# A change to a kernel

A Trainium2 kernel in Tile. Each change is traced through the code before it is run; then its result is given, and at the end why.

## The inputs

From the reference program:

~~~python
D_MODEL = 1024
BATCH = 1
SEQ = 128
DEPTH = 2
DEC_BATCH = 1
DEC_SEQ = 1024
PAST_LEN = 256
F32 = jnp.float32
GRID_W = 64
N_HEADS = 8
N_KV = 2
HEAD_DIM = 64
Q_GROUP = N_HEADS // N_KV
ATT_WIDTH = N_HEADS * HEAD_DIM
KV_WIDTH = N_KV * HEAD_DIM
ROPE_AXIS_DIM = HEAD_DIM // 2
ROPE_THETA = 10000.0
Q_BLOCK = 128
SC_WIDTH = D_MODEL - ATT_WIDTH
CONV_WIDTH = 3
C_HEADS = 8
C_DK = D_MODEL // C_HEADS
C_DV = D_MODEL // C_HEADS
C_WIDTH = C_HEADS * C_DK
CHUNK = 32
D_FF = 2816
N_ATTN_LAYERS = (DEPTH + 1) // 2
N_REC_LAYERS = DEPTH // 2
EVEN_IN_WIDTH = ATT_WIDTH + 2 * KV_WIDTH + 3 * SC_WIDTH
EVEN_SPLITS = (ATT_WIDTH, ATT_WIDTH + KV_WIDTH, ATT_WIDTH + 2 * KV_WIDTH,
               ATT_WIDTH + 2 * KV_WIDTH + SC_WIDTH, ATT_WIDTH + 2 * KV_WIDTH + 2 * SC_WIDTH)
ALPHA = (2 * DEPTH) ** 0.25
BETA = (8 * DEPTH) ** -0.25
EPS = 1e-6
kernel_name = 'hybrid_diffusion_prefix_trunk_step'
_drawn_inputs = setup_inputs
def setup_inputs(seed: int = 0) -> dict:
    key = jax.random.key(seed)
    ks = jax.random.split(key, 25)
    def nrm(idx, shape, scale):
        return jax.random.normal(ks[idx], shape, F32) * scale
    d_in = D_MODEL ** -0.5
    return {
        'x_prompt': nrm(0, (BATCH, SEQ, D_MODEL), 1.0),
        'x_sample': nrm(1, (DEC_BATCH, DEC_SEQ, D_MODEL), 1.0),
        'cache_k': nrm(2, (DEC_BATCH, N_ATTN_LAYERS, PAST_LEN, N_KV, HEAD_DIM), 1.0),
        'cache_v': nrm(3, (DEC_BATCH, N_ATTN_LAYERS, PAST_LEN, N_KV, HEAD_DIM), 1.0),
        'state_hgrn': nrm(4, (DEC_BATCH, N_REC_LAYERS, 2, C_HEADS, C_DK, C_DV), 0.5),
        'c': nrm(5, (DEC_BATCH, D_MODEL), 1.0),
        'c_ctx': nrm(6, (D_MODEL,), 1.0),
        'w_mod': nrm(7, (DEPTH, D_MODEL, 6 * D_MODEL), 0.5 * d_in),
        'b_mod': nrm(8, (DEPTH, 6 * D_MODEL), 0.02),
        'ln1_g': 1.0 + nrm(9, (DEPTH, D_MODEL), 0.02),
        'ln1_b': nrm(10, (DEPTH, D_MODEL), 0.02),
        'ln2_g': 1.0 + nrm(11, (DEPTH, D_MODEL), 0.02),
        'ln2_b': nrm(12, (DEPTH, D_MODEL), 0.02),
        'attn_w_in': nrm(13, (N_ATTN_LAYERS, D_MODEL, EVEN_IN_WIDTH), d_in),
        'attn_q_gain': 1.0 + nrm(14, (N_ATTN_LAYERS, HEAD_DIM), 0.02),
        'attn_k_gain': 1.0 + nrm(15, (N_ATTN_LAYERS, HEAD_DIM), 0.02),
        'sconv_w': nrm(16, (N_ATTN_LAYERS, CONV_WIDTH, SC_WIDTH), CONV_WIDTH ** -0.5),
        'attn_w_out': nrm(17, (N_ATTN_LAYERS, ATT_WIDTH + SC_WIDTH, D_MODEL), (ATT_WIDTH + SC_WIDTH) ** -0.5 * BETA),
        'hgrn_w_in': nrm(18, (N_REC_LAYERS, D_MODEL, 5 * C_WIDTH), d_in),
        'hgrn_lb_logits': nrm(19, (DEPTH, 2, C_WIDTH), 0.5),
        'hgrn_norm_g': 1.0 + nrm(20, (N_REC_LAYERS, C_DV), 0.02),
        'hgrn_w_out': nrm(21, (N_REC_LAYERS, C_WIDTH, D_MODEL), C_WIDTH ** -0.5 * BETA),
        'ffn_w_up': nrm(22, (DEPTH, D_MODEL, 2 * D_FF), d_in),
        'ffn_conv_w': nrm(23, (DEPTH, CONV_WIDTH, 2 * D_FF), CONV_WIDTH ** -0.5),
        'ffn_w_down': nrm(24, (DEPTH, D_FF, D_MODEL), D_FF ** -0.5 * BETA),
    }
def setup_inputs(seed=0):
    import zlib
    import numpy as np
    out = dict(_drawn_inputs(seed))
    spreads = {}
    factors = {'cache_k': 8.0,
     'cache_v': 8.0,
     'state_hgrn': 8.0,
     'attn_q_gain': 8.0,
     'attn_k_gain': 9.023,
     'hgrn_norm_g': 48.764}
    for name, (base, spread) in spreads.items():
        noise = np.random.default_rng([zlib.crc32(name.encode()), seed]).standard_normal(out[name].shape)
        drawn = base * np.exp(spread * noise) if base else spread * noise
        out[name] = jnp.asarray(drawn.astype(out[name].dtype))
    for name, factor in factors.items():
        out[name] = (out[name] * factor).astype(out[name].dtype)
    return out
~~~

## The kernel

This version passes the check below. Parts that the changes do not touch are left out, as marked.

~~~python
from contextlib import ExitStack
import numpy as np
import concourse.bass as bass
import concourse.tile as tile
from concourse import mybir
from concourse.masks import make_identity
F32 = mybir.dt.float32
F32R = mybir.dt.float32r
U8 = mybir.dt.uint8
I32 = mybir.dt.int32
AF = mybir.ActivationFunctionType
ALU = mybir.AluOpType
ET = mybir.EngineType
ALL = {ET.PE, ET.Activation, ET.Pool, ET.DVE, ET.SP}
AX = mybir.AxisListType
PSUM = bass.MemoryType.PSUM
P = 128
D = 1024
KT = 8
NT = 9
NTOK = 1152
FF = 2816
NF = 22
DEPTH = 2
ALPHA = float((2 * DEPTH) ** 0.25)
EPS = 1e-6
GRID_W = 64
HD = 64
PW = 1160
# ... lines 30 to 35 stand in the diff
    [(1, 768, 770, 384)],
]
FGROUPS = [[0, 1], [2, 3, 4, 5], [6, 7, 8, 9], [10, 11, 12, 13], [14, 15, 16, 17], [18, 19, 20, 21]]
def r32(ap):
    return ap.bitcast(F32)
def oidx(t):
    return 0 if t == 0 else 129 + 128 * (t - 1)
def hsegs(c, padded):
    return [(cond, h0 if padded else y0, n) for cond, y0, h0, n in GSEG[c]]
FILL = {"arrays": 2, "level": 4, "state": 2, "out": 4}
EARLY = 3
class Halves:
    def __init__(self, halves):
        self.halves = halves
    def ks(self, k, kk, c0, n):
        return self.halves[k // 4][:, k % 4:k % 4 + kk, c0:c0 + n]
    def k(self, k, c0, n):
        return self.halves[k // 4][:, k % 4, c0:c0 + n]
def build(tc, ins, outs, consts):
    nc = tc.nc
    ctx = ExitStack()
    mm = nc.tensor.matmul
    cst = ctx.enter_context(tc.tile_pool(name="cst", reuse_waits="tile", bufs=1))
    wp = ctx.enter_context(tc.tile_pool(name="wp", reuse_waits="tile", bufs=1))
    hp = ctx.enter_context(tc.tile_pool(name="hp", reuse_waits="tile", bufs=1))
    dp = ctx.enter_context(tc.tile_pool(name="dp", bufs=1, space=bass.MemoryType.DRAM))
    def mm3(ps, l, r, start, stop):
        mm(ps, l[0], r[0], start=start, stop=False)
        mm(ps, l[0], r[1], start=False, stop=False)
        mm(ps, l[1], r[0], start=False, stop=stop)
    def wraw(src, a, b, ring=None):
        pool, bufs = ring or (wp, 2)
        raw = pool.tile([P, 1024], F32, tag="wraw", bufs=bufs, name="wraw")
        nc.sync.dma_start(raw[:, :a * b].rearrange("p (a b) -> p a b", b=b), src)
        return raw, a, b
    def wsplit(raw, a, b, ring=None, eng=None):
        n = a * b
        pool, bufs = ring or (wp, 3)
        hi = pool.tile([P, 1024], F32R, tag="whi", bufs=bufs, name="whi")
        lo = pool.tile([P, 1024], F32R, tag="wlo", bufs=bufs, name="wlo")
        nc.scalar.activation(hi[:, :n], raw[:, :n], AF.Copy)
        (eng or nc.gpsimd).tensor_tensor(lo[:, :n], raw[:, :n], r32(hi[:, :n]), op=ALU.subtract)
        return (hi[:, :n].rearrange("p (a b) -> p a b", b=b),
                lo[:, :n].rearrange("p (a b) -> p a b", b=b))
    def wload(src, a, b, ring=None, eng=None):
        return wsplit(*wraw(src, a, b), ring, eng)
    def wcols(w, c0, n=P):
        return w[:, c0:c0 + n].rearrange("(k p) f -> p k f", p=P)
# ... lines 84 to 95 left out
    fcw = cst.tile([P, 264], F32, name="fcw")
    sil = cst.tile([P, 2, KT], F32, name="sil")
    mods = cst.tile([P, 2, 2, 48], F32, name="mods")
    s1 = cst.tile([P, 2, KT], F32, name="s1")
    hgb = cst.tile([P, 2, 2, 2, 2, KT], F32, name="hgb")
    lbc = cst.tile([P, 2, 16], F32, name="lbc")
    gd = [[dp.tile([2, D], F32, name=f"gd{l}{a}") for a in range(2)] for l in range(2)]
    def mod_col(l, cond, j, k):
        return mods[:, l, cond, j * KT + k:j * KT + k + 1]
    def mod_chunk(l, f0, psp, tag):
# ... lines 106 to 109 left out
        pending.append(finish)
    def mod_pieces(l, f0, psp, tag):
        wm = ins["w_mod"][l].rearrange("(k p) f -> p k f", p=P)
        raws = {}
        def load(a):
            raws[a] = accp.tile([P, 1024], F32, tag="mraw", bufs=2, name="mraw")
            nc.sync.dma_start(raws[a].rearrange("p (a b) -> p a b", b=512), wm[:, 2 * a:2 * a + 2, f0:f0 + 512])
        def compute(a):
            if a == 0:
                raws["acc"] = accp.tile([P, 2, 512], F32, tag="macc", bufs=mbufs, name="macc")
            acc, raw = raws["acc"], raws.pop(a)
# ... lines 121 to 128 left out
        def finish():
            c0 = f0 // P
# ... lines 131 to 140 left out
    def mod_finish(keep=0):
        while len(pending) > keep:
            pending.pop(0)()
    def gate_store(l, j):
        for cond in range(2):
            nc.sync.dma_start(gd[l][j // 3][cond].rearrange("(k p) -> p k", p=P), mods[:, l, cond, j * KT:(j + 1) * KT])
# ... lines 147 to 149 left out
    def new_h(padded=True):
        hT = tuple(Halves([hp.tile([P, 4, PW], F32R, tag=f"h{q}{a}", name=f"h{q}{a}") for a in range(2)])
# ... lines 152 to 167 left out
    def ln_stats(z, small, two=False):
        st = small.tile([P, 2, 6], F32, tag="bst", bufs=3, name="bst")
        mv = small.tile([P, 4], F32, tag="bmv", bufs=3, name="bmv")
        for hf in range(2):
# ... lines 172 to 183 left out
        nc.vector.scalar_tensor_tensor(z, p2, 1.0, z if other is None else other, op0=ALU.mult, op1=ALU.add,
                                       accum_out=mv[:, 0:1])
        nc.vector.tensor_scalar(mv[:, 1:2], mv[:, 0:1], -1.0 / D, None, op0=ALU.mult)
        nc.scalar.activation(p2 if junk is None else junk, z, AF.Square, bias=mv[:, 1:2], accum_out=mv[:, 2:3])
# ... lines 188 to 193 left out
    def affine_rows(pool, l, i):
        gb = pool.tile([P, 2, D], F32, tag="gb", name="gb")
        for a, name in enumerate(("ln2_g", "ln2_b") if i else ("ln1_g", "ln1_b")):
            nc.sync.dma_start(gb[:, a, :], ins[name][l].partition_broadcast(P))
        return gb
# ... lines 199 to 201 left out
    def ln_affine(xn, gb, out, dst, eng=None):
# ... lines 203 to 206 left out
    def ln_out(c, xns, l, i, bank, tmp, hT, segs, ks=range(0, KT, 2)):
        for k0 in ks:
            t2 = tmp()[:, :768].rearrange("p (a b) -> p a b", b=384)
# ... lines 210 to 224 left out
            for cond, h0, n in segs:
                hi = hT[0].ks(k0, 2, h0, n)
                lo = hT[1].ks(k0, 2, h0, n)
# ... lines 228 to 231 left out
    pu = qk.enter_context(tc.tile_pool(name="puA", reuse_waits="tile", bufs=1, space=PSUM))
    w_in = ins["attn_w_in"][0]
    hT = new_h()
    def bank(name):
        return pd.tile([P, 512], F32, tag="d", name=name)
    with ExitStack() as st:
        pd = st.enter_context(tc.tile_pool(name="pdS", reuse_waits="tile", bufs=5, space=PSUM))
        sp = st.enter_context(tc.tile_pool(name="sp", reuse_waits="tile", bufs=1))
# ... lines 240 to 249 left out
        ps = bank("psA")
# ... lines 251 to 259 left out
        def load_x(q):
            cols = slice(q * 256, (q + 1) * 256)
            xq.append(sp.tile([P, NT, 256], F32, tag="xq", bufs=3, name="xq"))
# ... lines 263 to 266 left out
        def modulation(b):
            parts = []
            for a in range(2):
                raw = sp.tile([P, 4, 2, P], F32, tag="mr", bufs=6, name="mr")
                for j in range(2):
                    nc.sync.dma_start(raw[:, :, j, :], wm[:, 4 * a:4 * a + 4, j, b * P:(b + 1) * P])
                hi = sp.tile([P, 4, 256], F32R, tag="mhi", bufs=4, name="mhi")
# ... lines 274 to 295 left out
            ht = sp.tile([P, NTOK], F32, tag="ht", bufs=2, name="ht")
# ... lines 297 to 327 left out
        ps = bank("psB")
        nc.tensor.transpose(ps[:, 0:P], rB, ident)
        nc.vector.tensor_copy(colB, ps[:, 0:P])
        ps = bank("psC")
# ... lines 332 to 349 left out
    av = ap.enter_context(tc.tile_pool(name="av", reuse_waits="tile", bufs=1))
# ... lines 351 to 358 left out
        ps = pu.tile([P, 3, 512], F32, tag="u", name="psu")
# ... lines 360 to 365 left out
    with ExitStack() as st:
        wk = st.enter_context(tc.tile_pool(name="wk", reuse_waits="tile", bufs=1))
        st.enter_context(qk)
        pus = [st.enter_context(tc.tile_pool(name="puA2", reuse_waits="tile", bufs=1, space=PSUM)), pu]
        pd = st.enter_context(tc.tile_pool(name="pdA", reuse_waits="tile", bufs=2, space=PSUM))
        def work(shape, tag, bufs=2):
# ... lines 372 to 381 left out
        for a, src in enumerate(("cache_k", "cache_v")):
# ... lines 383 to 472 left out
    sp_ = ap.enter_context(tc.tile_pool(name="scp", reuse_waits="tile", bufs=1))
    sc32 = sp_.tile([P, 4, SW], F32, name="sc32")
    with ExitStack() as st:
        wk = st.enter_context(tc.tile_pool(name="wkc", reuse_waits="tile", bufs=1))
        accp, mbufs = wk, 2
        pu = st.enter_context(tc.tile_pool(name="puC0", reuse_waits="tile", bufs=2, space=PSUM))
        pd = st.enter_context(tc.tile_pool(name="pdC0", reuse_waits="tile", bufs=2, space=PSUM))
# ... lines 480 to 487 left out
            pr = wk.tile([P, 3, IW], F32, tag="pr", bufs=1, name="pr")
# ... lines 489 to 503 left out
    with ExitStack() as st:
        at = st.enter_context(tc.tile_pool(name="at", reuse_waits="tile", bufs=1))
        pB = st.enter_context(tc.tile_pool(name="pB", reuse_waits="tile", bufs=8, space=PSUM))
        def bank(name):
            return pB.tile([P, 512], F32, tag="b", name=name)
# ... lines 509 to 515 left out
        steps = pieces
# ... lines 517 to 522 left out
            qs = wp.tile([P, 1024], F32, tag="wraw", bufs=2, name="qs").rearrange(
                "p (h a d) -> p h a d", a=2, d=HD)
# ... lines 525 to 607 left out
            PT = wp.tile([P, 1024], F32R, tag=("wlo", "whi")[turn["kt"] % 2], bufs=3, name="PT").rearrange(
                "p (a b) -> p a b", b=512)
            PTs[i] = PT
            if i % 5 == 5 - 1:
                p32 = wp.tile([P, 1024], F32, tag="wraw", bufs=2, name="p32")[:, :512]
# ... lines 613 to 693 left out
        for a, b in ((768, SW), (384, 768), (0, 384)):
            for j in range(4):
                hi = rhsb[0][:, j, a:b]
# ... lines 697 to 701 left out
    xd = [dp.tile([NTOK, D], F32, name=f"xd{n}") for n in range(2)]
    sd = [dp.tile([NF, P, SW], F32, name=f"sd{n}") for n in range(2)]
    xh = [dp.tile([NTOK, D], F32, name=f"xh{n}") for n in range(2)]
    ogd = dp.tile([8, P, NTOK], F32, name="ogd")
    ypool = {}
    def open_y(n):
        ypool["st"] = ExitStack()
        ypool["p"] = ypool["st"].enter_context(tc.tile_pool(name=f"yp{n}", reuse_waits="tile", bufs=1, side="right"))
    def new_y():
        return [ypool["p"].tile([P, D], F32, tag=f"y{t}", name=f"y{t}") for t in range(NT)]
    def cond_of(t):
        return 0 if t == 0 else 1
    def rows_of(x, t):
        return x[t * P:(t + 1) * P, :]
    def out_projection():
        wk = prj.enter_context(tc.tile_pool(name="wk3", reuse_waits="tile", bufs=1))
        pt_ = prj.enter_context(tc.tile_pool(name="ptB", reuse_waits="tile", bufs=2, space=PSUM))
        pd = prj.enter_context(tc.tile_pool(name="pdB", reuse_waits="tile", bufs=3, space=PSUM))
        ln_scales(0, 0)
        hT = rhsA
        w_out = ins["attn_w_out"][0]
        def w_unit(n):
            hf, kk = n // 4, n % 4
# ... lines 725 to 736 left out
        def tmp():
            return wk.tile([P, 768], F32, tag="ht", bufs=2, name="ht")
# ... lines 739 to 743 left out
        todo, pss = [], {}
        def products(t, hf):
            o = oidx(t)
            if hf == 0:
                pss[t] = pd.tile([P, 2, 512], F32, tag="d", name="psd")
            for k in range(KT):
                w = units[4 * hf + k // 2]
                mm3(pss[t][:, hf, :], (rhsA[0].k(k, o, P), rhsA[1].k(k, o, P)),
                    (w[0][:, k % 2, :], w[1][:, k % 2, :]), k == 0, k == KT - 1)
# ... lines 753 to 777 left out
    wpre = []
    def up_cols(l, n):
        return wcols(ins["ffn_w_up"][l], (n // 2 if n % 2 else NF + n // 2) * P), KT, P
    def ffn_raws(l):
        wpre.extend(wraw(*up_cols(l, n)) for n in range(2))
    def ffn_splits(l, n, eng=None):
        for _ in range(n):
            wpre.append(wsplit(*wpre.pop(0), eng=eng))
    def down_unit(l, u):
        w_dn = ins["ffn_w_down"][l].rearrange("(f p) d -> p f d", p=P)
        f0, hf = (0, u) if u < 2 else (2 + 4 * ((u - 2) // 4) + 2 * (u % 2), (u - 2) // 2 % 2)
        return w_dn[:, f0:f0 + 2, hf * 512:(hf + 1) * 512], 2, 512
    def ffn_up(l, hT, mod_list, xdst, steps, y, dw):
        with ExitStack() as st:
            fp = st.enter_context(tc.tile_pool(name=f"fp{l}", reuse_waits="tile", bufs=1))
            nonlocal accp, mbufs
            accp, mbufs = fp, 2
            pd = st.enter_context(tc.tile_pool(name=f"pdF{l}", reuse_waits="tile", bufs=2, space=PSUM))
            pu = st.enter_context(tc.tile_pool(name=f"puF{l}", reuse_waits="tile", bufs=2, space=PSUM))
            N = 2 * NF
            ws = {0: wpre.pop(0), 1: wpre.pop(0)}
            raws = {2: wraw(*up_cols(l, 2))}
            pss, cvs, pieces = {}, {}, []
            def bank():
                return pd.tile([P, 512], F32, tag="d", name="psl")
            def tmp():
                return fp.tile([P, 768], F32, tag="ht", bufs=2, name="ht")
            def products(n, order):
                if n not in pss:
                    pss[n] = pu.tile([P, 3, 512], F32, tag="u", name="psu")
                w, ps = ws[n], pss[n]
                for c, k in order:
                    a = c * OW
                    mm3(ps[:, c, :IW], (w[0][:, k, :], w[1][:, k, :]),
                        (hT[0].k(k, a, IW), hT[1].k(k, a, IW)), k == 0, k == KT - 1)
            def conv(n):
                ps, f = pss.pop(n), n // 2 if n % 2 else NF + n // 2
                t = fp.tile([P, SW], F32, tag="cv", bufs=4, name="cv")
                t3 = t.rearrange("p (a b) -> p a b", b=OW)
                cw = [fcw[:, l * 132 + q * 44 + f:l * 132 + q * 44 + f + 1] for q in range(3)]
                if n == N - 1:
                    last = fp.tile([P, 3, IW], F32, tag="last", name="last")
                    nc.scalar.activation(last, ps[:, :, :IW], AF.Copy)
                    ps = last
                nc.scalar.activation(t3, ps[:, :, 1:1 + OW], AF.Copy, scale=cw[1])
                nc.vector.scalar_tensor_tensor(t3, ps[:, :, 0:OW], cw[0], t3, op0=ALU.mult, op1=ALU.add)
                nc.vector.scalar_tensor_tensor(t3, ps[:, :, 2:2 + OW], cw[2], t3, op0=ALU.mult, op1=ALU.add)
                if n % 2 == 0:
                    nc.scalar.activation(t, t, AF.Silu)
                else:
                    nc.vector.tensor_tensor(t, t, cvs[n - 1], op=ALU.mult)
                cvs[n] = t
            def order(c):
                return [(c, k) for k in range(KT)]
            def store(n):
                if n > 0 and n % 2:
                    nc.sync.dma_start(sd[l][n // 2], cvs.pop(n))
                    cvs.pop(n - 1)
            def prepare(n):
                if n + 3 < N:
                    raws[n + 3] = wraw(*up_cols(l, n + 3))
                elif n + 3 - N < 2:
                    raws[n + 3] = wraw(*down_unit(l, n + 3 - N))
                if n + 2 < N:
                    ws[n + 2] = wsplit(*raws.pop(n + 2))
            def mods_ahead():
                for a in range(2):
                    if not pieces and mod_list:
                        fs = mod_pieces(*mod_list.pop(0), pd, "d")
                        pieces.extend([(fs, b) for b in range(4)])
                    if pieces:
                        fs, b = pieces.pop(0)
                        fs[0](b)
                        ready.append((fs, b))
            ready, ends = [], []
            gb = affine_rows(fp, l, 0)
            for n in range(N):
                while ends and ends[0][0] <= n - 2:
                    ends.pop(0)[1]()
                if n == 0:
                    for c in (2, 1, 0):
                        todo = steps.get(c - 1, [])
                        for x in range(2):
                            for kh in range(2):
                                products(x, order(c)[4 * kh:4 * kh + 4])
                                if todo:
                                    todo.pop(0)(bank, tmp)
                    nc.scalar.activation(gb, gb, AF.Copy, scale=ALPHA)
                elif n > 1:
                    products(n, order(2) + order(1) + order(0) if n < N - 1 else
                             [(c, 4 * kh + k) for kh in range(2) for c in (2, 1, 0) for k in range(4)])
                ws.pop(n)
                store(n - 2)
                if n == N - 1:
                    for u in range(2):
                        dws[u] = wsplit(*raws.pop(N + u))
                if n:
                    conv(n - 1)
                prepare(n)
                for fs, b in ready:
                    fs[1](b)
                    if b == 3:
                        ends.append((n, fs[2]))
                ready.clear()
                if 2 <= n <= 18 and n % 2 == 0:
                    t = NT - n // 2
                    residual(y[t], gb, (nc.gpsimd, nc.gpsimd))
                if 4 <= n <= 20 and n % 2 == 0:
                    t = NT + 1 - n // 2
                    nc.sync.dma_start(rows_of(xdst, t), y[t])
                if n >= 1:
                    mods_ahead()
                if n == 32:
                    gate_store(l, 5)
                if n == N - 4:
                    for a in range(2):
                        sraws.append(sraw(l, a, dw))
                if n == N - 1:
                    for f in range(2):
                        split_s(l, f, dw)
                if l == 0 and n == 20:
                    gate_store(1, 2)
            conv(N - 1)
            store(N - 1)
# ... lines 902 to 907 stand in the diff
        return raw
    dws, parts = {}, {}
    def split_s(l, f, dw):
        gi = next(i for i, grp in enumerate(FGROUPS) if f in grp)
        n, a = f - FGROUPS[gi][0], gi % 2
        if n == 0:
            parts[gi] = [Halves([hp.tile([P, 4, PW], F32R, tag=f"h{q}{a}", name=f"s{q}{a}")]) for q in range(2)]
        raw = sraws.pop(0)
# ... lines 916 to 922 stand in the diff
            lp = st.enter_context(tc.tile_pool(name=f"lp{l}", reuse_waits="tile", bufs=1))
            pl = st.enter_context(tc.tile_pool(name=f"plF{l}", reuse_waits="tile", bufs=2, space=PSUM))
            su = st.enter_context(ExitStack())
            pd = su.enter_context(tc.tile_pool(name=f"pdD{l}", reuse_waits="tile", bufs=6, space=PSUM))
            y = new_y()
            NU = NF
            us, raws = dws, {}
            def split_unit(u):
                us[u] = wsplit(*raws.pop(u), (lp, 3) if u in (5, 6, 7, 8, 12, 13, 14, 18, 19, 20) else None)
            def raw_unit(u):
                if u < NU:
                    raws[u] = wraw(*down_unit(l, u))
            def lbank():
                return pl.tile([P, 512], F32, tag="l", name="psl")
            def x1_tile():
                return lp.tile([P, D], F32, tag="xx", bufs=2, name="x1")
            rows = lp.tile([P, 2, D], F32, name="rows")
            def products(ps, gi, t, units):
                o = oidx(t)
                s, m = parts[gi], len(FGROUPS[gi])
                for n in range(m):
                    w = us[units[n // 2]]
                    mm3(ps, (s[0].k(n, o, P), s[1].k(n, o, P)), (w[0][:, n % 2, :], w[1][:, n % 2, :]),
                        n == 0, n == m - 1)
            later, xxs, gb = [], {}, None
            def x1_pair(n):
                if n < 18:
                    xx = x1_tile()
# ... lines 951 to 960 stand in the diff
                    units = [hf] if gi == 0 else [4 * gi - 2 + 2 * hf, 4 * gi - 1 + 2 * hf]
                    nxt = [2, 3] if units == [1] else [] if gi == 0 else [units[0] + 2, units[0] + 3]
                    last = gi == len(FGROUPS) - 2
                    if last and hf:
                        nxt += [units[0] + 4]
                    for t in range(NT - 1, -1, -1):
                        ps = pd.tile([P, 512], F32, tag="d", name="psd")
                        products(ps, gi, t, units)
                        if gi == 0:
                            nc.scalar.activation(y[t][:, cols], ps, AF.Copy)
                        else:
                            nc.vector.tensor_tensor(y[t][:, cols], y[t][:, cols], ps, op=ALU.add)
                        if t in (8, 6, 3) and nxt:
                            u = nxt.pop(0)
                            split_unit(u)
                            raw_unit(u + 2)
                        if t in (7, 5, 4, 2) and nf < FGROUPS[gi + 1][-1] + 1 and (t > 3 or gi == 0):
                            if gi == 0 or nf < FGROUPS[gi + 1][0] + 2 * (hf + 1):
                                split_s(l, nf, dw)
                                nf += 1
                        if gi == 1 and t == 1 and hf == 0:
# ... lines 982 to 988 stand in the diff
                            n = 9 * hf + NT - 1 - t
                            if n % 2 == 0:
                                x1_pair(n + 2)
                            nc.gpsimd.tensor_tensor(yy, yy, rows[:, cond_of(t), cols], op=ALU.mult)
                            later.append((yy, xxs.pop(n)))
                            if len(later) > 2:
                                a, b = later.pop(0)
                                nc.vector.tensor_tensor(a, a, b, op=ALU.add)
            for a, b in later:
                nc.vector.tensor_tensor(a, a, b, op=ALU.add)
            su.close()
            pw = st.enter_context(tc.tile_pool(name=f"pwF{l}", reuse_waits="tile", bufs=3, space=PSUM))
            gi = len(FGROUPS) - 1
            todo, behind, end = [], [], None
            def settle(t):
# ... lines 1004 to 1008 left out
                behind = tail(t, y, gb, x1_tile, lbank, lp, todo)
            for t in range(NT - 1, -1, -1):
                ps = pw.tile([P, 2, 512], F32, tag="w", name="psw")
                products(ps[:, 0, :], gi, t, [NU - 4, NU - 3])
                if t == NT - 1:
# ... lines 1014 to 1016 left out
                if todo:
                    todo.pop(0)()
                products(ps[:, 1, :], gi, t, [NU - 2, NU - 1])
                if todo:
                    todo.pop(0)()
                p2 = ps.rearrange("p a b -> p (a b)")
                nc.vector.tensor_tensor(p2, p2, rows[:, cond_of(t), :], op=ALU.mult)
                end = ln_sums(y[t], p2, lp)
# ... lines 1025 to 1031 left out
    def tail0(t, y, gb, x1_tile, bank, lp, todo):
        if t == NT - 1:
            ln_scales(0, 1)
            state["h"] = tuple(Halves([hp.tile([P, 4, PW], F32R, tag=f"h{q}0", name=f"h{q}0"),
                                       parts[len(FGROUPS) - 1][q].halves[0]]) for q in range(2))
        if t % 3 == 0:
            c = t // 3
            fs = [lambda bank, tmp, k0=k0: ln_out(c, y[3 * c:3 * c + 3], 0, 1, bank, tmp, state["h"], hsegs(c, False),
                                                  (k0,)) for k0 in range(0, KT, 2)]
            def tmp():
                return lp.tile([P, 768], F32, tag="ht", bufs=2, name="ht")
            n = (0, 3, 4)[c]
            later0.extend(fs[n:])
            now = [lambda f=f: f(bank, tmp) for f in fs[:n]]
            if c:
                todo.append(lambda: None)
            now[2:2] = [lambda: None] * (c == 2)
            todo += now
        return []
    state = {}
    region = ExitStack()
    region.enter_context(tc.manual_schedule(engines=ALL))
    open_y(0)
    y = new_y()
    prj = ExitStack()
    steps = {0: out_projection()}
    prj.close()
    dwx = ExitStack()
    dw = dwx.enter_context(tc.tile_pool(name="dw", reuse_waits="tile", bufs=1))
    ffn_up(0, rhsA, mod_todo + [(1, f0) for f0 in range(512, 6144, 512)], xd[0], steps, y, dw)
# ... lines 1062 to 1071 left out
    hT = state["h"]
    gpx, gsx, psx = ExitStack(), ExitStack(), ExitStack()
    gp = gpx.enter_context(tc.tile_pool(name="gp", reuse_waits="tile", bufs=1))
    gs = gsx.enter_context(tc.tile_pool(name="gs", reuse_waits="tile", bufs=1))
    pm = psx.enter_context(tc.tile_pool(name="pmG", reuse_waits="tile", bufs=2, space=PSUM))
    pp = psx.enter_context(tc.tile_pool(name="ppG", reuse_waits="tile", bufs=2, space=PSUM))
    psc = psx.enter_context(tc.tile_pool(name="pscG", reuse_waits="tile", bufs=4, space=PSUM))
# ... lines 1079 to 1090 left out
        ps = pp.tile([P, 512], F32, tag="p", name="psp")
# ... lines 1092 to 1111 left out
    def t3(ap):
        return ap.rearrange("p (a b) -> p a b", b=P)
    class Head:
# ... lines 1115 to 1186 left out
        def level(self, lv, c):
# ... lines 1188 to 1192 left out
            for q3 in range(3):
                c0 = c * 384 + q3 * P
# ... lines 1195 to 1197 left out
            for half, arrs in ((0, slice(0, 2)), (1, slice(2, 4))):
                x = X[:, arrs, cols].rearrange("p a (n s r) -> p a n s r", s=2, r=hh)[:, :, :, half, :]
                eng = nc.vector if half else nc.gpsimd
# ... lines 1201 to 1274 left out
        hi, lo = (q.ks(a, n, c * 384, 384) for q in hT)
        nc.scalar.activation(hi, r32(lo), AF.Copy)
        eng.tensor_tensor(lo, r32(lo), r32(hi), op=ALU.subtract)
# ... lines 1278 to 1303 left out
    wts, raws = {}, {}
    def raw_of(n):
        raws[n] = wraw(wcols(w_in, seq[n][0]), KT, P) if n < NS else out_raw(n - NS)
    def split_of(n):
        wts[n] = wsplit(*raws.pop(n), eng=nc.vector)
# ... lines 1309 to 1326 left out
    def early():
        for t in range(NT - 1, -1, -1):
            pss = [pp.tile([P, 512], F32, tag="p", name="pse") for _ in range(2)]
# ... lines 1330 to 1338 left out
    todo = projections()
# ... lines 1340 to 1342 left out
        for _ in range(n):
# ... lines 1344 to 1355 left out
    def tmp():
        ring["h"] += 1
        return hts[ring["h"] % 2]
# ... lines 1359 to 1381 left out
    rp = rsx.enter_context(tc.tile_pool(name="rp", reuse_waits="tile", bufs=1, side="right"))
    gb = affine_rows(rp, 0, 1)
    nc.scalar.activation(gb, gb, AF.Copy, scale=ALPHA)
    rest = list(range(NT - 1, -1, -1))
    def residual_steps(n):
        ts = [rest.pop(0) for _ in range(min(n, len(rest)))]
# ... lines 1388 to 1401 left out
        for _ in chunk_steps(wf[0], hd.ev_f(1) if n == 0 else evf, c):
# ... lines 1403 to 1415 left out
    for h in range(8):
# ... lines 1417 to 1420 left out
        steps = end_of(pq(h + 1)) - 6 * FILL["state"] if nh else end_of(pg(7))
# ... lines 1422 to 1430 left out
        if h == 7:
# ... lines 1432 to 1436 left out
            wq = wqx.enter_context(tc.tile_pool(name="wq", reuse_waits="tile", bufs=1, side="right"))
# ... lines 1438 to 1496 left out
        for _ in res:
            pass
    gpx.close()
    prj = ExitStack()
    wk = prj.enter_context(tc.tile_pool(name="wkH", reuse_waits="tile", bufs=1))
    units = {}
    def out_unit(h, raw):
        units[h] = flat(wsplit(*raw, (wk, 4) if h < 7 else None, nc.vector if h % 2 else None))
# ... lines 1505 to 1510 left out
    for _ in todo:
        pass
    psx.close()
    def recurrence_out():
        pt_ = prj.enter_context(tc.tile_pool(name="ptH", reuse_waits="tile", bufs=2, space=PSUM))
        pd = prj.enter_context(tc.tile_pool(name="pdH", reuse_waits="tile", bufs=3, space=PSUM))
        def pbank():
            return pt_.tile([P, 512], F32, tag="t", name="psl")
        def tmp():
            return wk.tile([P, 768], F32, tag="ht", bufs=2, name="ht")
        def normalized(c):
            return [lambda bank, tmp, k0=k0: ln_out(c, y[3 * c:3 * c + 3], 1, 0, bank, tmp, hT, hsegs(c, True), (k0,))
                    for k0 in range(0, KT, 2)]
        todo, end, xs = [], None, []
        def load_x(t):
            xx = wk.tile([P, D], F32, tag="wraw", bufs=3, name="xx")
            nc.sync.dma_start(xx, rows_of(xh[1], t))
            xs.append(xx)
        load_x(8)
        for t in range(NT - 1, -1, -1):
# ... lines 1531 to 1534 left out
            ps = pd.tile([P, 2, 512], F32, tag="d", name="psd")
            for hf in range(2):
                cols = slice(hf * 512, (hf + 1) * 512)
                for h in range(EARLY, 8):
                    w = units[h]
                    mm3(ps[:, hf, :], (hT[0].k(h, t * P, P), hT[1].k(h, t * P, P)), (w[0][:, cols], w[1][:, cols]),
                        h == EARLY, h == 7)
                if hf == 0 and end:
                    end()
                    if t % 3 == 2:
                        todo += normalized((t + 1) // 3)
                elif todo:
                    todo.pop(0)(pbank, tmp)
                if hf and todo and t < 2:
                    todo.pop(0)(pbank, tmp)
            p2, xx = ps.rearrange("p a b -> p (a b)"), xs.pop(0)
            nc.vector.tensor_tensor(p2, p2, y[t], op=ALU.add)
            nc.vector.tensor_tensor(p2, p2, rows[:, cond_of(t), :], op=ALU.mult)
            end = ln_sums(y[t], p2, wk, xx, xx)
            if t < 2:
                ffn_splits(1, 1, nc.vector)
            for q in hT:
                for half in q.halves:
                    if t in (8, 0):
                        zero_pads(half, PADS[2:] if t else PADS[:2])
        end()
        return todo + normalized(0)
    steps = {0: recurrence_out()}
    prj.close()
    wqx.close()
    def tail1(t, y, gb, x1_tile, bank, lp, todo):
        dst = outs[0][0] if t == 0 else outs[1][0, (t - 1) * P:t * P, :]
# ... lines 1567 to 1575 stand in the diff
    region.close()
    ctx.close()
def _tables():
    n = 1024
    row = np.repeat(np.arange(n // GRID_W, dtype=np.float32), GRID_W)
    col = np.tile(np.arange(GRID_W, dtype=np.float32), n // GRID_W)
    inv = np.power(np.float32(10000.0), -np.arange(0, 32, 2, dtype=np.float32) / np.float32(32)).astype(np.float32)
    ang = np.concatenate([row[:, None] * inv, col[:, None] * inv], axis=-1).astype(np.float32)
    c, s = np.cos(ang), np.sin(ang)
    ct = np.concatenate([c[:, :16], c[:, :16], c[:, 16:], c[:, 16:]], axis=-1)
    stb = np.concatenate([-s[:, :16], s[:, :16], -s[:, 16:], s[:, 16:]], axis=-1)
    def lay(a):
        a = np.concatenate([a, a], axis=-1).reshape(8, 128, 128).transpose(1, 0, 2)
        return np.ascontiguousarray(a.astype(np.float32))
    i = np.arange(128)
# ... lines 1591 to 1598 left out
def kernel(**inputs):
# ... lines 1600 to 1611 left out
    for i, (shape, dtype) in enumerate(_OUTS):
        dt = mybir.dt.from_np(np.dtype(dtype))
        outs.append(nc.dram_tensor(f"out_{i}_dram", shape, dt, kind="ExternalOutput").ap())
# ... lines 1615 to 1617 left out
    return tuple(r.results[0][f"out_{i}_dram"] for i in range(len(_OUTS)))
~~~

## The check

Each version is built for the chip and then run in the instruction-level simulator with its race detector on. The run must end, and the outputs must be finite and agree with the reference within bounds. A version can fail by a data race, a semaphore race, a deadlock, NaN or inf, wrong values, a read of memory that it has not written, or a refusal by the build. The simulator fills memory that was never written with NaN and refuses most reads of bytes that still belong to an earlier tile. Tile gives a tile its slot at its first write; tiles of one tag take their slots in the order in which the code first writes them, while other ready work may be reordered; a deadlock over slots is found when the kernel is built.

## Change 1, to the kernel above

~~~diff
--- before.py
+++ after.py
@@ -30,6 +30,8 @@
 IW = 388
 OW = 386
 SW = 3 * OW
+HW = 580
+HO = HW - 2
 GSEG = [
     [(0, 0, 1, 128), (1, 128, 130, 256)],
     [(1, 384, 386, 384)],
@@ -902,6 +904,229 @@
             for _, f in ends:
                 f()
     sraws = []
+    def ffn_up_fast(l, hT, steps, y):
+        N0 = 6
+        fs = ExitStack()
+        fp = fs.enter_context(tc.tile_pool(name=f"fq{l}", reuse_waits="tile", bufs=1))
+        first, fgs = ExitStack(), ExitStack()
+        fg = fgs.enter_context(tc.tile_pool(name=f"fg{l}", reuse_waits="tile", bufs=1))
+        pd = first.enter_context(tc.tile_pool(name=f"pdF{l}", reuse_waits="tile", bufs=2, space=PSUM))
+        pu = first.enter_context(tc.tile_pool(name=f"puF{l}", reuse_waits="tile", bufs=2, space=PSUM))
+        ws = {0: wpre.pop(0), 1: wpre.pop(0)}
+        raws = {2: wraw(*up_cols(l, 2))}
+        pss, cvs = {}, {}
+        def bank():
+            return pd.tile([P, 512], F32, tag="d", name="psl")
+        def tmp():
+            return fg.tile([P, 768], F32, tag="ht", bufs=2, name="ht")
+        def taps(f):
+            return [fcw[:, l * 132 + q * 44 + f:l * 132 + q * 44 + f + 1] for q in range(3)]
+        def products(n, order):
+            if n not in pss:
+                pss[n] = pu.tile([P, 3, 512], F32, tag="u", name="psu")
+            w, ps = ws[n], pss[n]
+            for c, k in order:
+                a = c * OW
+                mm3(ps[:, c, :IW], (w[0][:, k, :], w[1][:, k, :]),
+                    (hT[0].k(k, a, IW), hT[1].k(k, a, IW)), k == 0, k == KT - 1)
+        def conv(n):
+            ps = pss.pop(n)
+            t = fp.tile([P, 1160], F32, tag="t", bufs=3, name="cv")[:, :SW]
+            t3 = t.rearrange("p (a b) -> p a b", b=OW)
+            cw = taps(n // 2 if n % 2 else NF + n // 2)
+            nc.scalar.activation(t3, ps[:, :, 1:1 + OW], AF.Copy, scale=cw[1])
+            nc.vector.scalar_tensor_tensor(t3, ps[:, :, 0:OW], cw[0], t3, op0=ALU.mult, op1=ALU.add)
+            nc.vector.scalar_tensor_tensor(t3, ps[:, :, 2:2 + OW], cw[2], t3, op0=ALU.mult, op1=ALU.add)
+            if n % 2 == 0:
+                nc.scalar.activation(t, t, AF.Silu)
+            else:
+                nc.vector.tensor_tensor(t, t, cvs.pop(n - 1), op=ALU.mult)
+            cvs[n] = t
+        tp, ts, held = None, {}, None
+        def put(n, j, x, eng):
+            hi, lo = (ts[n][q][:, j, :] for q in range(2))
+            nc.scalar.activation(hi, x, AF.Copy)
+            eng.tensor_tensor(lo, x, r32(hi), op=ALU.subtract)
+        def sums(j):
+            b = []
+            for a, c0 in ((0, 0), (0, HW - 2), (1, 0), (1, HW - 2)):
+                x = fp.tile([P, HW], F32, tag="S", bufs=4, name="b")
+                nc.vector.tensor_tensor(x, *(r32(hT[q].k(4 * a + j, c0, HW)) for q in range(2)), op=ALU.add)
+                b.append(x)
+            b11, b12, b21, b22 = b
+            nc.vector.tensor_tensor(b11, b12, b11, op=ALU.subtract)
+            put(1, j, b11, nc.gpsimd)
+            nc.vector.tensor_tensor(held[:, j, :], b22, b12, op=ALU.subtract)
+            nc.vector.tensor_tensor(b22, b22, b11, op=ALU.subtract)
+            put(2, j, b22, nc.gpsimd)
+            nc.vector.tensor_tensor(b21, b21, b22, op=ALU.subtract)
+            put(4, j, b21, nc.gpsimd)
+        for n in range(N0):
+            if n == 0:
+                for c in (2, 1, 0):
+                    todo = steps.get(c - 1, [])
+                    for x in range(2):
+                        for kh in range(2):
+                            products(x, [(c, 4 * kh + k) for k in range(4)])
+                            if todo:
+                                todo.pop(0)(bank, tmp)
+            elif n > 1:
+                products(n, [(c, k) for c in (2, 1, 0) for k in range(KT)])
+            ws.pop(n)
+            if n > 2 and n % 2:
+                nc.sync.dma_start(sd[l][n // 2 - 1], cvs.pop(n - 2))
+            if n:
+                conv(n - 1)
+            if n + 3 < N0 + 2:
+                raws[n + 3] = wraw(*up_cols(l, n + 3))
+            if n + 2 < N0:
+                ws[n + 2] = wsplit(*raws.pop(n + 2))
+            if n == 0:
+                for t in range(NT - 1, -1, -1):
+                    nc.sync.dma_start(rows_of(xd[l], t), y[t])
+                ypool["st"].close()
+            if n == 1:
+                fgs.close()
+                tps = ExitStack()
+                tp = tps.enter_context(tc.tile_pool(name=f"tp{l}", reuse_waits="tile", bufs=1, side="right"))
+                for m in (1, 2, 4):
+                    ts[m] = [tp.tile([P, 4, HW], F32R, tag=f"T{m}{q}", name=f"T{m}{q}") for q in range(2)]
+                ts[3] = [hT[q].halves[0][:, :, HW:2 * HW] for q in range(2)]
+                held = tp.tile([P, 4, HW], F32, tag="u", bufs=2, name="held")
+            if 1 <= n <= 4:
+                sums(n - 1)
+        conv(N0 - 1)
+        first.close()
+        for j in range(4):
+            put(3, j, held[:, j, :], nc.vector)
+        pq = fs.enter_context(tc.tile_pool(name=f"pq{l}", reuse_waits="tile", bufs=4, space=PSUM))
+        P0, NP = N0 // 2, NF
+        NO = 7 * (NP - P0)
+        wts, S, pr = {}, {}, {P0: (raws.pop(N0 + 1)[0], raws.pop(N0)[0])}
+        def pair_raws(p):
+            if p < NP:
+                pr[p] = tuple(wraw(*up_cols(l, 2 * p + 1 - x))[0] for x in range(2))
+        def weight_sums(p, part):
+            a, b = pr[p]
+            a11, a12, a21, a22 = a[:, :512], a[:, 512:], b[:, :512], b[:, 512:]
+            if part == 0:
+                S[p] = [fp.tile([P, HW], F32, tag="S", bufs=4, name="S")[:, :512] for _ in range(4)]
+                nc.vector.tensor_tensor(S[p][0], a21, a22, op=ALU.add)
+                nc.vector.tensor_tensor(S[p][1], S[p][0], a11, op=ALU.subtract)
+            else:
+                nc.vector.tensor_tensor(S[p][2], a11, a21, op=ALU.subtract)
+                nc.vector.tensor_tensor(S[p][3], a12, S[p][1], op=ALU.subtract)
+        def operand(o):
+            if o >= NO:
+                return
+            p, q = P0 + o // 7, o % 7
+            if q == 1:
+                weight_sums(p, 0)
+            if q == 2:
+                weight_sums(p, 1)
+            a, b = pr[p]
+            src = (a[:, :512], None, None, None, a[:, 512:], b[:, 512:], None)[q]
+            if src is None:
+                src = S[p][{1: 1, 2: 2, 3: 0, 6: 3}[q]]
+            if o % 2 == 0:
+                wts[o // 2] = [wp.tile([P, 1024], F32R, tag=tag, bufs=3, name=tag) for tag in ("whi", "wlo")]
+            hi, lo = (w[:, 512 * (o % 2):512 * (o % 2) + 512] for w in wts[o // 2])
+            nc.scalar.activation(hi, src, AF.Copy)
+            nc.gpsimd.tensor_tensor(lo, src, r32(hi), op=ALU.subtract)
+            if q == 5:
+                pair_raws(p + 1)
+        def moving(q, k, c0):
+            if q in (0, 4, 6):
+                return [hT[x].k(k + (4 if q else 0), (HW - 2 if q == 6 else 0) + c0, HW // 2) for x in range(2)]
+            m = {1: 2, 2: 3, 3: 1, 5: 4}[q]
+            return [ts[m][x][:, k, c0:c0 + HW // 2] for x in range(2)]
+        def product(o, ps):
+            q = o % 7
+            w = [x[:, 512 * (o % 2):512 * (o % 2) + 512].rearrange("p (k f) -> p k f", f=P) for x in wts[o // 2]]
+            for a in range(2):
+                for k in range(4):
+                    mm3(ps[:, a, :HW // 2], (w[0][:, k, :], w[1][:, k, :]), moving(q, k, a * (HW // 2)),
+                        k == 0, k == 3)
+        def two(ap):
+            return ap.rearrange("p (a b) -> p a b", b=HW // 2)
+        def conv_first(p, x, u):
+            t = fp.tile([P, 1160], F32, tag="t", bufs=3, name="t")[:, :2 * HO].rearrange("p (a b) -> p a b", b=HO)
+            nc.scalar.activation(t, u[:, :, 1:1 + HO], AF.Copy, scale=taps(p + NF * x)[1])
+            return t
+        def conv_rest(p, x, u, t):
+            for c0 in (0, 2):
+                nc.vector.scalar_tensor_tensor(t, u[:, :, c0:c0 + HO], taps(p + NF * x)[c0], t, op0=ALU.mult,
+                                               op1=ALU.add)
+        def keep(p, t):
+            nc.sync.dma_start(sd[l][p][:, :2 * HO].rearrange("p (a b) -> p a b", b=HO), t)
+        for o in range(4):
+            operand(o)
+        nc.sync.dma_start(sd[l][P0 - 1], cvs.pop(N0 - 1))
+        old = None
+        for p in range(P0, NP):
+            last = p == NP - 1
+            u = tp.tile([P, 4, HW], F32, tag="u", bufs=2, name="u")
+            us = [u[:, 2 * x:2 * x + 2, :] for x in range(2)]
+            e1 = fp.tile([P, HW], F32, tag="e1", name="e1")
+            for q in range(7):
+                o = 7 * (p - P0) + q
+                operand(o + 4)
+                if last and q == 3:
+                    for x in range(2):
+                        raws[x] = wraw(*down_unit(l, x))
+                    for f in range(2):
+                        raw = tp.tile([P, 4, HW], F32, tag=f"T1{f}", name="sraw").rearrange(
+                            "p a b -> p (a b)")[:, :SW]
+                        nc.sync.dma_start(raw, sd[l][f])
+                        sraws.append(raw)
+                if last and q == 4:
+                    dws[0] = wsplit(*raws.pop(0))
+                if last and q == 6:
+                    split_s(l, 0, None)
+                    split_s(l, 1, None)
+                ps = pq.tile([P, 2, 512], F32, tag="q", name="psq")
+                if old and q == 0:
+                    old["t2"] = conv_first(p - 1, 1, old["us"][1])
+                    conv_rest(p - 1, 1, old["us"][1], old["t2"])
+                    old["t1"] = conv_first(p - 1, 0, old["us"][0])
+                if old and q == 1:
+                    nc.scalar.activation(old["t2"], old["t2"], AF.Silu)
+                    conv_rest(p - 1, 0, old["us"][0], old["t1"])
+                if old and q == 2:
+                    nc.vector.tensor_tensor(old["t1"], old["t1"], old["t2"], op=ALU.mult)
+                if old and q == 3:
+                    keep(p - 1, old["t1"])
+                product(o, ps)
+                add = nc.vector.tensor_tensor
+                b, e = ps[:, :, :HW // 2], two(e1)
+                c11, c12, c21, c22 = (two(u[:, x, :]) for x in range(4))
+                if q == 0:
+                    nc.scalar.activation(e, b, AF.Copy)
+                elif q == 1:
+                    add(c12, e, b, op=ALU.add)
+                elif q == 2:
+                    add(c21, c12, b, op=ALU.add)
+                elif q == 3:
+                    add(c22, c21, b, op=ALU.add)
+                    add(c12, c12, b, op=ALU.add)
+                elif q == 4:
+                    add(c11, e, b, op=ALU.add)
+                elif q == 5:
+                    add(c21, c21, b, op=ALU.add)
+                elif q == 6:
+                    add(c12, c12, b, op=ALU.add)
+            old = {"us": us}
+        dws[1] = wsplit(*raws.pop(1))
+        t2 = conv_first(NP - 1, 1, us[1])
+        conv_rest(NP - 1, 1, us[1], t2)
+        t1 = conv_first(NP - 1, 0, us[0])
+        nc.scalar.activation(t2, t2, AF.Silu)
+        conv_rest(NP - 1, 0, us[0], t1)
+        nc.vector.tensor_tensor(t1, t1, t2, op=ALU.mult)
+        keep(NP - 1, t1)
+        tps.close()
+        fs.close()
+        open_y(2)
     def sraw(l, f, pool):
         raw = pool.tile([P, SW], F32, tag="sraw", bufs=2, name="sraw")
         nc.sync.dma_start(raw, sd[l][f])
@@ -916,7 +1141,7 @@
         hi, lo = (p.k(n, 0, SW) for p in parts[gi])
         nc.scalar.activation(hi, raw, AF.Copy)
         nc.vector.tensor_tensor(lo, raw, r32(hi), op=ALU.subtract)
-        if f + 2 < NF:
+        if dw and f + 2 < NF:
             sraws.append(sraw(l, f + 2, dw))
     def ffn_down(l, xsrc, dw, tail, pre):
         with ExitStack() as st:
@@ -951,10 +1176,29 @@
                     for a in range(2):
                         hf, t = (n + a) // 9, NT - 1 - (n + a) % 9
                         xxs[n + a] = xx[:, a * 512:(a + 1) * 512]
-                        nc.sync.dma_start(xxs[n + a], rows_of(xsrc, t)[:, hf * 512:(hf + 1) * 512])
-            nf, nu = 2, 2
+                        nc.sync.dma_start(xxs[n + a], rows_of(xsum, t)[:, hf * 512:(hf + 1) * 512])
+            nf = 2
             raw_unit(2)
             raw_unit(3)
+            while len(sraws) < 2:
+                sraws.append(sraw(l, 2 + len(sraws), dw))
+            stream, xsum = [], xsrc
+            if l:
+                gb = affine_rows(lp, l, 0)
+                nc.scalar.activation(gb, gb, AF.Copy, scale=ALPHA)
+                xsum = xh[1]
+                def residual_of(t, gb):
+                    x = x1_tile()
+                    nc.sync.dma_start(x, rows_of(xsrc, t))
+                    yield
+                    yield
+                    for a, op in enumerate((ALU.mult, ALU.add)):
+                        nc.gpsimd.tensor_tensor(x, x, gb[:, a, :], op=op)
+                        yield
+                    yield
+                    nc.sync.dma_start(rows_of(xsum, t), x)
+                    yield
+                stream = [s for t in range(NT) for s in (residual_of(t, gb),) * 6]
             for gi, grp in enumerate(FGROUPS[:-1]):
                 for hf in range(2):
                     cols = slice(hf * 512, (hf + 1) * 512)
@@ -982,7 +1226,9 @@
                             gate_load(l, 5, rows)
                         if gi == len(FGROUPS) - 3 and t == 1 and hf:
                             x1_pair(0)
-                        if gi == 1 and t == 1 and hf and l:
+                        if gi and stream:
+                            next(stream.pop(0))
+                        if last and l and t == 8 and hf == 0:
                             gb = affine_rows(lp, l, 1)
                         if last:
                             yy = y[t][:, cols]
@@ -1567,9 +1813,9 @@
         v, g = nc.vector, nc.gpsimd
         eng = [(slice(0, 512), (v, v)), (slice(512, D), (v, g))] if t == 0 else [(slice(0, D), (v, g))]
         return [lambda: ln_affine(y[t], gb, x1_tile(), dst, eng)]
+    ffn_up_fast(1, hT, steps, y)
     dwx = ExitStack()
     dw = dwx.enter_context(tc.tile_pool(name="dw1", reuse_waits="tile", bufs=1))
-    ffn_up(1, hT, [], xd[1], steps, y, dw)
     ffn_down(1, xd[1], dw, tail1, {})
     ypool["st"].close()
     dwx.close()
~~~

### Trace

1. The diff, hunk by hunk.
   - Constants: `HW = 580`, `HO = 578`.
   - New `ffn_up_fast`: pools `fq1`, `fg1`, `pdF1`, `puF1`, then `tp1` (right side) and `pq1`; tags `t`, `S`, `e1`, `ht`, `T1x`..`T4x`, `u`, `q`; `wp` rings `wraw`, `whi`, `wlo`; DRAM `sd[1]`, `xd[1]`. It runs a 2x2 Strassen-Winograd product per feature pair.
   - `split_s`: prefetch only when `dw` is set.
   - `ffn_down`: `sraws` refill, `xsum`, a residual stream for l = 1, `gb` loaded twice.
   - Call site: `ffn_up(1, ...)` replaced.

2. PSUM banks. First phase: `pdF1` holds 2 one-bank slots, `puF1` 2 slots of `[P,3,512]` F32, 3 banks each: 8. After `first.close()`, `pq1` holds 4 slots of 2 banks: 8. A product writes `ps[:, a, :290]`, one bank per a, and each group of 12 matmuls (k = 0..3) ends before the other bank's group starts. No two groups share a bank.

3. Geometry. Padded width is 1160 = 2·580; the old outputs cover 3·386 = 1158 columns. Column blocks start at 0 and `HW - 2` = 578, ending at 1158. Outputs per block: 578, so 2·578 = 1156. Does 1156 cover every token? `oidx(8)` = 129 + 896 = 1025, plus 128 ends at 1153, below 1156. Columns 1156 and 1157 of `sd[1][p]` stay unwritten for p ≥ 3, yet `sraw` and the T1 load read `sd[l][f]` whole, 1158 wide. For f = 0, 1, 2 the first phase stores `cvs` of width SW, all 1158 columns. For f ≥ 3, `keep` writes `[:, :2 * HO]` = 1156 columns, so two columns of DRAM are never written in `sd[1]`.

4. Is that read a fault? `raw = pool.tile([P, SW]...)`, `nc.sync.dma_start(raw, sd[l][f])` takes NaN if the DRAM is uninitialised, and `split_s` then computes `hi` and `lo` over `p.k(n, 0, SW)`. The matmul reads `s[0].k(n, o, P)` up to column 1152 only, so the NaN cannot reach an output. The question is whether the check objects to reading never-written DRAM. The simulator fills with NaN; a DMA copy of NaN, then an activation Copy and a subtract on NaN, put NaN "on the way". `sd` is a `dp` tile of the DRAM pool with its own allocation: nothing printed reuses it, and `sd[0]` is a separate tile. The check's words are "a read of memory that it has not written" and "NaN or inf". This hits for f = 3, the first `sraw` of a Strassen feature, on every schedule, unless another line writes those columns.

5. Does any other line write them? Candidates: `sd` itself is created by `dp.tile([NF, P, SW], ...)`; the printed writers are `store` in `ffn_up` (now called with l = 0 only), the first-phase store `sd[l][n // 2 - 1]` for n = 3, 5, and `sd[l][P0 - 1]`, giving f = 0, 1, 2, and `keep`. Left-out lines 1062 to 1071 and 1079 onward could name `sd[1]`: for instance as scratch for the recurrence. Nothing printed shows it; that stays undecided.

6. Strassen-Winograd algebra. With A from weights (a11 = k 0..3, a12 = k 4..7 of gate `a`; a21, a22 of `b`): S3 = a21 + a22 (index 0), S1 = S3 − a11, S2 = a11 − a21, S4 = a12 − S1. B: b11, b12 for k 0..3; b21, b22 for k 4..7. `sums`: b11 ← b12 − b11 = T1; held = b22 − b12 = T3; b22 ← b22 − T1 = T2; b21 ← b21 − T2 = −T4. Products: q0 a11·b11; q1 S1·T2; q2 S2·T3; q3 S3·T1; q4 a12·b21; q5 a22·(b21 − T2); q6 S4·b22. Combination: U2 = q0 + q1; c21 = U2 + q2; c22 = c21 + q3; c12 = U2 + q3 + q6; c11 = q0 + q4; c21 + q5. All match Winograd's form with T4 negated. `pr[P0] = (raws.pop(7), raws.pop(6))`: odd n = f, even n = NF + f, and `pair_raws` gives `2p+1` and `2p`. Row x = 0 is value f, x = 1 is gate NF + f with Silu. Consistent.

7. T3 placement. `ts[3] = hT[q].halves[0][:, :, HW:2*HW]`, written after the first phase by `put(3, ...)`. Later readers of halves[0]: q0 moves columns 0..579 only (two runs of 290). q4 and q6 use k + 4, halves[1]. So columns 580..1159 are free, and 578, 579 remain intact for b11. Width 580 fits PW = 1160. `sums` reads columns 578..1157 at n = 1..4, and the first-phase products of n = 5 still need hT; `put(3)` comes after that in order, and tile tracking orders the write after the matmuls.

8. Unwritten hT columns? `sums` reads up to 1158; old products read 2·386 + 388 = 1160. `zero_pads` covers pads at t 8 and 0. At n = 1 all of `steps` has run only if its list empties: c = 2, 1, 0 each offer four slots and `steps` has key 0 alone, consumed at c = 1 with 4 slots. `todo + normalized(0)` may exceed 4 by leftovers; at c = 1 the replaced code had the same four slots. By t < 2 two steps pop per tile, so the eight earlier steps (at t = 5 and t = 2) are popped: t = 4, 3, 2 and t = 1, 0 with two each give enough. Closed on that count.

9. Ring order, `S` tag with 4 slots for tiles of 2320 bytes. Four b tiles per j, four S per pair. S[p] is created at operand q = 1 of pair p, when operand q6 of the previous pair (S[3]) has been issued in code already. The `whi`/`wlo` ring: 3 slots, two operands each; operand o+4 is written before product o. At o = 0 operand 4 opens slot 2; at o = 2 operand 6 opens tile 3 on slot 0, whose products 0 and 1 are already issued. No cycle. `wraw` has 2 slots: `pr[p]` holds both until operand q5; `pair_raws(p+1)` is issued there, while `S[p][3]` was computed at q2, so q6 needs no raw. Both users precede. In the first phase raws 6 and 7 load at n = 3, 4: raw 5 is split at n = 3 after raw 6 is requested, 2 live. Good. For the last pair, `down_unit` raws are loaded at q == 3, after `operand(o+4)` passes NO; the q5 operand was issued at q = 1. `dws[0]` at q = 4 takes tile 77 after 133 operands (67 tiles, 0..66): slot reuse of tile 64, products up to 129 (q = 3 of last is o = 129). NO = 133, last o0 = 126, q = 4 is 130; tile 64 holds 128, 129, issued. `dws[1]` after all. No deadlock.

10. The `u` ring: held takes slot 0, P0's u slot 1, the next u waits for held's last read, `put(3)`, issued earlier. `t` ring of 3: `cvs` from N0 is stored before reuse. `T1{f}` sraw tiles reuse T1's slot while q3 is T1's last product: `moving(3)` uses `ts[1]`, and the new tile's DMA stands at the top of q == 3, before `product(o, ps)` for q = 3 is issued. Is T1 then overwritten too early? `m = {1: 2, 2: 3, 3: 1, 5: 4}[q]` at q = 3 gives ts[1], read after the sraw first write in code order.

11. Correction to check: tags. T1's tiles are `tag=f"T{m}{q}"`, so `T10`, `T11`; sraw uses `T1{f}`, the same tags, bufs 1. With p = 21 and q = 3, `nc.sync.dma_start(raw, sd[l][f])` is the first write of a new tile in T1's sole slot, and `product(o, ps)` afterwards reads the old T1. The slot release depends on all accessors of T1, product 129 among them, while that matmul stands later in program order. Under `manual_schedule(engines=ALL)` SP and PE are separate queues, so SP's DMA waits for PE's matmul at 129. Does anything before 129 on PE wait on SP after this DMA? Down raws precede the DMAs on SP; `keep(p-1)` at q = 3 follows them on SP but feeds no earlier product. `dws[0]` needs only the raws. So that wait is satisfiable if releases are formed from all accessors.

12. Space and operands. `tp1`: six 9280-byte tiles, 2 `u` of 9280: 74,240 bytes; `fq1`, its slots padded to 32 bytes: 13,920 + 9344 + 2336 = 25,600. `yp` closes first. The full sum cannot be formed. GpSimd operands (`put`, `operand`, `residual_of`) are all SBUF. DVE adds read one PSUM input each.

13. `ffn_down`, l = 1. `while len(sraws) < 2` appends f = 2 then 3; `split_s` later asks f+2 in order. For l = 0, `sraws` already holds 2. The stream has 54 + entries: 9·6 = 54 against gi 1..4 of 18 trips = 72. `residual_of` yields six times, so six `next` calls finish the store. `x1_pair(0)` runs at gi 3, t = 1, hf = 1, trip 53: t = 8 rows of `xsum` need only tile 8, whose store is the sixth step of t = 8's generator, call 54; trip 53 (0-based) performs it, but `x1_pair(0)` precedes `next` in that trip. `x1_pair(0)` reads `rows_of(xsum, 8)` and `rows_of(xsum, 7)`, and tile 8's store comes 6th.

14. Count that trip: gi = 1 trips 0..17, gi = 2 18..35, gi = 3 36..53; `len(FGROUPS) - 3` = 3; hf = 1, t = 1 is trip 36 + 9 + 7 = 52. Calls issued before it: 0..51, i.e. 52 calls; tile 8 owns calls 48..53, with the store at call 53 (code: load, then mult on the third, add on the fourth, a bare fifth, store on the sixth). So `x1_pair(0)` reads `xh[1]` row block 8 before that tile's store is issued. What lies there? `load_x(8)` in `recurrence_out` reads `rows_of(xh[1], 8)`: xh[1] holds the recurrence's earlier input residual, finite old data. Tile's dependency tracking orders by program order, so the read returns the stale rows, and the later store waits as WAR.

15. Consequence: output block t = 8, columns 0..511 (hf = 0, n = 0), gets the wrong residual: finite, with layer-0's scaled residual instead of ALPHA times the normalised x1. Half of 128 rows of the sample output, then layer-normalised, differ by order one. The t = 8, hf = 1 read comes later and is right. Is the residual order t = 0..8? `for t in range(NT)` ascends, so tile 8 is last. Is `next` placed after `x1_pair(0)` in the loop body? The hunk shows `x1_pair(0)` above `if gi and stream`. The call for trip 52 also runs afterwards.

16. Weighing. The stale read in step 14 is certain by count, ordered and finite. The unwritten DRAM columns of step 3 are met earlier, at f = 3, but the columns never reach an output; and left-out scratch use of `sd` may fill them. If the simulator objects to the DRAM read or to NaN in flight, G or E comes first. Tile's DRAM tile `sd[1]` of shape `[NF, P, SW]` could serve the recurrence as scratch, the printed lines do not show it. The certain fault is the early read of `xsum` block 8, so the forecast is wrong values, with the unwritten columns as the main rival.

Verdict before the run: it gives wrong values (chance of passing: 7 in 100).

### Result

The version produced NaN or inf.

~~~text
NonfiniteError: sd1_6170 has 256 nan elements, 0.17271157167530224%
~~~

## Trying a fix

Step 3 found this fault: 256 NaN elements are 128 partitions times columns 1156 and 1157 of a `[P, SW]` block of `sd1`, and 256 of 148224 is 0.1727%. The reads must stop at `2 * HO`. Steps 13 and 14 found another early read, of `xsum` block 8, cured by descending order.

~~~diff
--- before.py
+++ after.py
@@ -1077,6 +1077,6 @@
                     for f in range(2):
                         raw = tp.tile([P, 4, HW], F32, tag=f"T1{f}", name="sraw").rearrange(
-                            "p a b -> p (a b)")[:, :SW]
-                        nc.sync.dma_start(raw, sd[l][f])
+                            "p a b -> p (a b)")[:, :2 * HO]
+                        nc.sync.dma_start(raw, sd[l][f][:, :2 * HO])
                         sraws.append(raw)
                 if last and q == 4:
@@ -1129,6 +1129,6 @@
         open_y(2)
     def sraw(l, f, pool):
-        raw = pool.tile([P, SW], F32, tag="sraw", bufs=2, name="sraw")
-        nc.sync.dma_start(raw, sd[l][f])
+        raw = pool.tile([P, SW], F32, tag="sraw", bufs=2, name="sraw")[:, :2 * HO]
+        nc.sync.dma_start(raw, sd[l][f][:, :2 * HO])
         return raw
     dws, parts = {}, {}
@@ -1139,5 +1139,5 @@
             parts[gi] = [Halves([hp.tile([P, 4, PW], F32R, tag=f"h{q}{a}", name=f"s{q}{a}")]) for q in range(2)]
         raw = sraws.pop(0)
-        hi, lo = (p.k(n, 0, SW) for p in parts[gi])
+        hi, lo = (p.k(n, 0, 2 * HO) for p in parts[gi])
         nc.scalar.activation(hi, raw, AF.Copy)
         nc.vector.tensor_tensor(lo, raw, r32(hi), op=ALU.subtract)
@@ -1199,5 +1199,5 @@
                     nc.sync.dma_start(rows_of(xsum, t), x)
                     yield
-                stream = [s for t in range(NT) for s in (residual_of(t, gb),) * 6]
+                stream = [s for t in range(NT - 1, -1, -1) for s in (residual_of(t, gb),) * 6]
             for gi, grp in enumerate(FGROUPS[:-1]):
                 for hf in range(2):
~~~

Every load of `sd` and every split now covers 1156 columns, all stored by `keep`, while the down products end at column 1153. With tile 8 first, its store is call 5 and that of tile 7 call 11, long before `x1_pair(0)` at trip 52; tile 0 is stored at call 53, before its read in group 4. No tile changes size. The remaining risks are a left-out reader of the two columns and a numeric fault of the new products that the NaN hid. Chance of passing: 77 in 100.

The patched version produced NaN or inf.

~~~text
NonfiniteError: gd11_86 has 131072 nan elements, 100%
~~~

### A second try, on top of the first

The reads of `sd1` no longer stop the run; another fault, which they hid, now shows. `gd11` is `gd[1][1]`, two rows of `D` = 1024. The 131072 NaN elements are one such row spread over 128 partitions, the likely form of `gate_load(l, 5, rows)` in group 1 of `ffn_down`. Its writer is `gate_store(l, 5)`, since 5 // 3 is 1. The only printed call stands in `ffn_up` at `n == 32`. Change 1 replaced `ffn_up(1, ...)` by `ffn_up_fast`, which has no such call, so for l = 1 nothing stores the gate. A repair has to issue that store before `ffn_down`. `ffn_up_fast` is the place, as it took over the duties of `ffn_up`. The values in `mods` exist by then: the layer 1 chunks up to column 6144 are in the list of `ffn_up(0, ...)`, and the old call passed an empty list.

~~~diff
--- before.py
+++ after.py
@@ -1063,4 +1063,5 @@
             operand(o)
         nc.sync.dma_start(sd[l][P0 - 1], cvs.pop(N0 - 1))
+        gate_store(l, 5)
         old = None
         for p in range(P0, NP):
~~~

The store writes both rows of `gd[1][1]` well before group 1 of `ffn_down` loads them, and the load waits for it. It takes no slot and reads only `mods`, which `ffn_up(0, ...)` finished: at most two pieces a step over 43 steps hold far more than the 48 of layer 1. The other duties of `ffn_up` at l = 1, the splits, `xd` and the residual, have counterparts. What remains is mainly a numeric or ordering fault later in `ffn_down`. Chance of passing: 82 in 100.

The patched version passed the check.

The run confirms the patch as a whole (it was not run on a chip). It cures for the check the read of unwritten columns, and it supplies the lost gate store; no overlap or part of the change is given up. The reversed tile order was not tested alone. The first forecast's "all stored by `keep`" holds only for layer 1 from feature 3 on: the first phase stores features 0 to 2, and for layer 0 `store` writes all. The second try asks for the gate store before `ffn_down`; by the code it need only stand before the `gate_load` in group 1. That `mods` is complete rests partly on the left-out `mod_todo`.

## Why change 1 failed

The rule that decides the first fault is the checker's: memory never written holds NaN, and a DMA that reads it fails, whether or not an output depends on it. Before the change `store` wrote each `cvs` tile at the full width `SW`, so a whole-block read was safe.

The second fault falls under the same rule, but there the value is used: without the store the gate rows take whatever the memory held. Its store stood in the loop of `ffn_up`, and a gate that is loaded must first be stored, whether by the code that replaces that loop or elsewhere before the `gate_load`.

In the first fault no output depends on the unwritten columns 1156 and 1157: the last down product starts at column 1025 and ends at 1152. The next paragraph speaks of this first fault.

On a chip. Only the checker objects to this; by the code and the pages no harm to the result on a chip follows (not run).

The trace in hindsight. Steps 3 and 4 had the cause, even f = 3. Step 5 left it undecided ("could name `sd[1]`"), and step 16 ranked it below the stale residual because "the columns never reach an output". That was the error: the check fails NaN where it is read, and the `sraw` of f = 3 stands before the loop over gi, so ahead of `x1_pair(0)`.

Step 13 puts `x1_pair(0)` at trip 53; step 14 recounts it correctly as trip 52, before call 53. That fault is real by the code, but no run showed it. What the stale rows hold, in steps 14 and 15, is unproved.

No step listed what the removed `ffn_up(1, ...)` did; its `if n == 32: gate_store(l, 5)` would have shown the lost store. Step 1 lists tags up to `T4x`, but `ts[3]` is a view of `hT` without a tile of its own. Step 6 first calls `a` the gate; by `up_cols` it is the value, as the end of that step says. Step 9's "tile 77" should be tile 67. Step 8 reaches eight pops only with the one at t = 5, which it omits; the slots still suffice. The wait in step 11 is satisfiable: the patched version keeps that load at q == 3 and passed.

To carry over. When a rewritten producer stores a narrower range into a DRAM tile, compare its width with every whole-tile read, and treat never-written columns as a failure at that read even if no output uses them. When a call is removed, list its side stores, such as `gate_store`.
